# A change to a kernel

A Trainium2 kernel in raw Bass. Each change is traced through the code before it is run; then its result is given, and at the end why.

## The inputs

From the reference program:

~~~python
D_MODEL = 1024
BATCH = 1
SEQ = 512
DEPTH = 1
CTX_LEN = 256
GRID_W = 64
N_HEADS = 16
N_KV_HEADS = 4
GROUP = N_HEADS // N_KV_HEADS
HEAD_DIM = D_MODEL // N_HEADS
ATTN_WIDTH = N_HEADS * HEAD_DIM
KV_WIDTH = N_KV_HEADS * HEAD_DIM
WINDOW = 128
Q_BLOCK = 128
ROPE_BASE = 10000.0
CONV_WIDTH = D_MODEL
CONV_SIZE = 3
N_EXPERTS = 16
EXPERT_FF = D_MODEL
CAPACITY_FACTOR = 2
N_MOD = 6
IN_WIDTH = ATTN_WIDTH + 2 * KV_WIDTH + 3 * CONV_WIDTH + 2 * D_MODEL
EPS = 1e-6
NEG_INF = -1e30
GMLP_WIDTH = 768
GMLP_GROUPS = 4
GMLP_GROUP_DIM = GMLP_WIDTH // GMLP_GROUPS
GMLP_CHUNK = 128
HEAD_DIM_2 = 64
HEADS_PER_GROUP = 4
DILATED_GROUPS = ((128, 1), (512, 4), (2048, 16))
N_ATTN_GROUPS = 3
N_ATTN_HEADS = N_ATTN_GROUPS * HEADS_PER_GROUP
ATTN_WIDTH_2 = N_ATTN_HEADS * HEAD_DIM_2
ATTN_OUT_WIDTH = HEADS_PER_GROUP * HEAD_DIM_2
ATTN_BLOCK = 128
ROPE_THETA = 500000.0
ROT_DIM = HEAD_DIM_2 // 4
N_BRANCHES = 2
D_FF = 2816
CONV_WIDTH_2 = 3
_drawn_inputs = setup_inputs
def setup_inputs(seed=0):
    out = dict(first_inputs(seed))
    for name, value in second_inputs(seed + 1).items():
        if name != "x":
            out[name + "_2"] = value
    return out
def setup_inputs(seed=0):
    import zlib
    import numpy as np
    out = dict(_drawn_inputs(seed))
    spreads = {}
    factors = {'ctx': 3.696,
     'norm1_g': 5.212,
     'attn_sink': 8.0,
     'norm2_g': 6.415,
     'mix_norm_g_2': 4.801,
     'gmlp_norm_g_2': 8.0,
     'ffn_norm_g_2': 11.121,
     'conv_b_2': 31.946,
     'final_norm_g_2': 8.07}
    for name, (base, spread) in spreads.items():
        noise = np.random.default_rng([zlib.crc32(name.encode()), seed]).standard_normal(out[name].shape)
        drawn = base * np.exp(spread * noise) if base else spread * noise
        out[name] = jnp.asarray(drawn.astype(out[name].dtype))
    for name, factor in factors.items():
        out[name] = (out[name] * factor).astype(out[name].dtype)
    return out
~~~

## The kernel

This version passes the check below. Parts that the changes do not touch are left out, as marked.

~~~python
from contextlib import ExitStack
import numpy as np
import concourse.bass as bass
from concourse import mybir
P = 128
T = 512
D = 1024
L = 256
NE = 16
CAP = 64
FF = 2816
F32 = mybir.dt.float32
F32R = mybir.dt.float32r
BF16 = mybir.dt.bfloat16
I32 = mybir.dt.int32
ALU = mybir.AluOpType
ACT = mybir.ActivationFunctionType
AX = mybir.AxisListType
TWO_PI_INV = 0.15915494309189535
MAGIC = 12582912.0
C_COS, C_SIN, C_IOTA, C_FREQ, C_SIGN, C_ID = 0, 512, 1024, 1088, 1089, 1090
C_END = C_ID + 128
M_PREV, M_NEXT, M_ID = 0, 128, 256
# ... lines 24 to 26 left out
def two_pi_parts():
    parts, rest = [], 2.0 * np.pi
    for shift in (9, 21, 33):
        p = np.floor(rest * 2.0**shift) / 2.0**shift
        parts.append(float(p))
        rest -= p
    parts.append(float(np.float32(rest)))
    return parts
class Queues:
    def __init__(self, nc, ctx):
        self.nc = nc
        self.eng = {"pe": nc.tensor, "act": nc.scalar, "dve": nc.vector, "pool": nc.gpsimd, "sp": nc.sync}
        self.items = {k: [] for k in self.eng}
        self.sem = {k: ctx.enter_context(nc.semaphore(f"s_{k}")) for k in ("pe", "act", "dve", "pool")}
        self.count = {k: 0 for k in self.sem}
        self.seen = {k: {} for k in self.eng}
        self.ctx = ctx
        self.n_sems = 0
    def wait(self, e, tokens):
        for t in tokens:
            if t is None:
                continue
            if isinstance(t, list):
                self.wait(e, t)
                continue
            name, sem, value = t
            if self.seen[e].get(name, 0) >= value:
                continue
            self.seen[e][name] = value
            self.items[e].append(lambda sem=sem, value=value, e=e: self.eng[e].wait_ge(sem, value))
    def op(self, e, fn, *tokens, inc=True):
        self.wait(e, tokens)
        if inc:
            self.count[e] += 1
            sem = self.sem[e]
            self.items[e].append(lambda: fn(self.eng[e]).then_inc(sem, 1))
            return (e, sem, self.count[e])
        self.items[e].append(lambda: fn(self.eng[e]))
        return None
    def new_sem(self, name):
        return [name, self.ctx.enter_context(self.nc.semaphore(name)), 0]
    def dma(self, e, out, in_, s, *tokens):
        self.wait(e, tokens)
        s[2] += 16
        value, sem = s[2], s[1]
        self.items[e].append(lambda: self.eng[e].dma_start(out, in_).then_inc(sem, 16))
        return (s[0], sem, value)
    def load(self, out, in_, token):
        self.items["sp"].append(lambda: self.eng["sp"].dma_start(out, in_).then_inc(token[1], 16))
    def emit(self, e):
        for f in self.items[e]:
            f()
def build(nc, a, out):
    with ExitStack() as top:
        q = Queues(nc, top)
        sc = ExitStack()
        def sb(name, cols, dt=F32, stack=top, parts=P):
            return stack.enter_context(nc.sbuf_tensor(name, [parts, cols], dt))
        ps = top.enter_context(nc.psum_tensor("ps", [P, 8 * 512], F32))
        def bank(b, lo=0, hi=512):
            return ps[:, b * 512 + lo:b * 512 + hi]
        free = {b: None for b in range(8)}
        def mm(o, l, r, start, stop, *tokens, inc=False):
            return q.op("pe", lambda e: e.matmul(o, l, r, start=start, stop=stop, skip_group_check=True),
                        *tokens, inc=inc)
        def tr(o, i, ident, *tokens, inc=False):
            return q.op("pe", lambda e: e.transpose(o, i, ident), *tokens, inc=inc)
        def act(o, i, f, *tokens, bias=None, scale=None, accum=None):
            kw = {}
            if bias is not None:
                kw["bias"] = bias
            if scale is not None:
                kw["scale"] = scale
            if accum is not None:
                kw["accum_out"] = accum
            return q.op("act", lambda e: e.activation(o, i, f, **kw), *tokens)
        def tt(o, x, y, op, *tokens, e="dve"):
            return q.op(e, lambda g: g.tensor_tensor(o, x, y, op), *tokens)
        def ts(o, x, s1, s2, op0, op1, *tokens, e="dve"):
            return q.op(e, lambda g: g.tensor_scalar(o, x, s1, s2, op0, op1), *tokens)
        def ts1(o, x, s1, op0, *tokens, e="dve"):
            return q.op(e, lambda g: g.tensor_scalar(o, x, s1, None, op0), *tokens)
        def stt(o, x, s, y, op0, op1, *tokens):
            return q.op("dve", lambda g: g.scalar_tensor_tensor(o, x, s, y, op0, op1), *tokens)
        def cp(o, x, *tokens, e="dve"):
            return q.op(e, lambda g: g.tensor_copy(o, x), *tokens)
        NS = 4
# ... lines 114 to 118 left out
            def __init__(self, src, nk, cols, slot, after):
                self.src, self.nk, self.cols, self.slot = src, nk, cols, slot
                self.after = after
                sem = slot[1]
                sem[2] += 16
                self.token = (sem[0], sem[1], sem[2])
                self.raw = slot[0][:, 0:nk * cols].rearrange("p (k n) -> p k n", n=cols)
                self.released = None
                self.split = None
                self.steps = prepare_steps(self)
        def slab(src, nk, cols, pool=None, after=None):
            use = pool or slots
            s = Slab(src, nk, cols, use[slab.n % len(use)], after)
            slab.n += 1
            last = slab.last.get(s.slot[1][0])
            s.prev = last
            slab.last[s.slot[1][0]] = s
            slabs.append(s)
            return s
        slab.n = 0
        slab.last = {}
        def rows(w, k0, nk, c0, nc_):
            return w[k0 * P:(k0 + nk) * P, c0:c0 + nc_].rearrange("(k p) n -> p k n", p=P)
        wsp = []
        wfree = [None, None]
        state = {"nsplit": 0}
        def prepare(s):
            for _ in s.steps:
                pass
# ... lines 148 to 164 left out
        def advance():
            soon[:] = [g for g in soon if next(g, soon) is not soon]
        def ahead(s):
            prepare(s)
            k = plan.index(s)
            if k + 1 < len(plan) and slabs.index(plan[k + 1]) <= slabs.index(s) + 3:
                prepare(plan[k + 1])
        lb = {"banks": [0, 1], "n": 0}
        def next_bank():
            b = lb["banks"][lb["n"] % len(lb["banks"])]
            lb["n"] += 1
            return b
        late = []
        def flush():
            run = late[:]
            late.clear()
            for f in run:
                f()
        def lin_t(*args):
            for _ in lin_steps(*args):
                pass
# ... lines 186 to 203 left out
        def lin_steps(parts, hh, hl, N, evac, *tokens):
# ... lines 205 to 210 left out
            for n, s in enumerate(parts):
                ahead(s)
                hi, lo, tok, i = s.split
                for m in range(nm):
# ... lines 215 to 217 left out
                    for k in range(s.nk):
# ... lines 219 to 223 left out
                        mm(o, hi[:, k, c], hl[:, base + k, 0:N], False, False)
                        t = mm(o, lo[:, k, c], hh[:, base + k, 0:N], False, last,
                               inc=last or (k == s.nk - 1 and m == nm - 1))
                    if m == nm - 1:
# ... lines 228 to 233 left out
        def lin_units(s, hh, hl, N, evac, *tokens):
            prepare(s)
            hi, lo, tok, i = s.split
            n = plan.index(s) + 1
            near = n < len(plan) and slabs.index(plan[n]) <= slabs.index(s) + 3
            if near and s in early:
                soon.append(plan[n].steps)
            for m in range(s.cols // P):
# ... lines 242 to 244 left out
                for k in range(s.nk):
                    g = [t[k] if isinstance(t, dict) else t for t in tokens]
                    mm(o, hi[:, k, c], hh[:, k, 0:N], k == 0, False, free[b], tok, *g)
                    mm(o, hi[:, k, c], hl[:, k, 0:N], False, False)
                    t = mm(o, lo[:, k, c], hh[:, k, 0:N], False, k == s.nk - 1, inc=k == s.nk - 1)
                    if k == s.nk - 1:
                        wfree[i] = t
# ... lines 252 to 258 left out
        def lin_n(s, hh, hl, toks, evac, *tokens):
            ahead(s)
            hi, lo, tok, i = s.split
            for n, cols in enumerate(toks):
                b = next_bank()
                o = bank(b, 0, s.cols)
                for k in range(s.nk):
                    w = (free[b], tok) if k == 0 else ()
                    g = [t[k] if isinstance(t, dict) else t for t in tokens]
                    mm(o, hh[:, k, cols], hi[:, k, :], k == 0, False, *w, *g)
                    mm(o, hl[:, k, cols], hi[:, k, :], False, False)
                    t = mm(o, hh[:, k, cols], lo[:, k, :], False, k == s.nk - 1, inc=k == s.nk - 1)
                free[b] = evac(n, o, t)
            wfree[i] = t
# ... lines 273 to 290 left out
        tb = sb("tb", 1540)
        state["tb"] = None
        X = sb("X", 4096)
        x_d = nc.dram_tensor("x_spill", (P, 4096), F32, kind="Internal").ap()
# ... lines 295 to 307 left out
        KR = sb("KR", 8192, F32R, sc1)
        M = sb("M", 4096, F32, sc1)
        A = sb("A", 4096, F32, sc1)
        V = sb("V", 1536, F32, sc1)
# ... lines 312 to 315 left out
        H = sb("H", 8192, F32R, sc1)
        Hh = H[:, 0:4096].rearrange("p (c t) -> p c t", t=T)
        Hl = H[:, 4096:8192].rearrange("p (c t) -> p c t", t=T)
        def vec_rows(s, dst, *vs):
            r = 0
            t = None
            for v in vs:
                n = v.shape[0]
                t = q.dma("act", dst[r:r + n, :], v, s)
                r += n
            return t
        def r128(v):
            return v.rearrange("(a p) -> a p", p=P)
# ... lines 329 to 348 left out
        free[0] = t_vt1
# ... lines 350 to 356 left out
        def mod_slab(s, n):
# ... lines 358 to 361 left out
            s.released = t
            t = cp(mrow[:, :], ps[0:2, b * 512:b * 512 + 256], t, state.get("mrow"))
            for h in range(2):
                t2 = tr(bank(b, 256 + 2 * h, 258 + 2 * h), mrow[:, h * P:(h + 1) * P], ident[0:2, 0:2], t,
                        inc=h == 1)
            state["mrow"] = t2
            for h in range(2):
                c = 2 * n + h
                t = ts1(modv[:, c, :], bank(b, 256 + 2 * h, 258 + 2 * h), bmod[:, c:c + 1], ALU.add, t2)
            free[b] = t
            return t
        sums = []
        def mod_late(s, n):
            i = n % 2
            o = acc2[:, i * 256:i * 256 + 256]
            t = ts1(o, s.raw[:, 0, :], cTv[:, 0, 0:1], ALU.mult, s.token, t_c, state.get(("acc2", i)))
            for k in range(1, 8):
                t = stt(o, s.raw[:, k, :], cTv[:, k, 0:1], o, ALU.mult, ALU.add, t)
                if k == 7:
                    s.released = t
                if k % 2:
                    yield
            def pe():
                for h in range(2):
                    t2 = mm(bank(5, 256 + h, 257 + h), o[:, h * P:(h + 1) * P], onesrow[:, 0:1], True, True, t,
                            free[5], t_onesrow, inc=h == 1)
                state[("acc2", i)] = t2
                state["mod"] = tt(modv[:, 2 * n:2 * n + 2, 0], bank(5, 256, 258), bmod[:, 2 * n:2 * n + 2], ALU.add,
                                  t2, free[5])
                free[5] = [state["mod"], free[5]] if free[5] else state["mod"]
            sums.append(pe)
        def to_t(src, ntile, dst, t_in):
            for c in range(8):
                b = next_bank()
                for i in range(ntile):
                    t = tr(bank(b, i * P, (i + 1) * P), src[:, i, c * P:(c + 1) * P], ident,
                           *((free[b], t_in, t_id) if i == 0 else ()), inc=i == ntile - 1)
                if c % 2:
                    t = cp(dst[:, c, :], bank(b, 0, ntile * P), t)
                else:
                    t = act(dst[:, c, :], bank(b, 0, ntile * P), ACT.Copy, t)
                t_dst[c] = free[b] = t
        class Norm:
            def __init__(self, b, acc, N=T, weights=None, bufs=None, e="dve", after=None):
                self.b, self.N, self.g, self.n, self.e = b, N, weights, 0, e
                self.acc = acc
                self.bufs = bufs or [tb[:, 0:512], tb[:, 512:1024]]
                after = after or state["tb"]
                self.tok = {0: after, 1: after}
                self.sum = after
            def add(self, c, x, *tokens):
                i = self.n % 2
                o = self.acc if self.n == 0 else self.bufs[i][:, 0:self.N]
                sc_ = None if self.g is None else self.g[:, c:c + 1]
                t = act(o, x, ACT.Square, *tokens, self.sum if self.n == 0 else self.tok[i], scale=sc_)
                self.square, self.squared = o, t
                if self.n:
                    t = self.tok[i] = tt(self.acc, self.acc, o, ALU.add, t, self.sum, e=self.e)
                self.sum = t
                self.n += 1
            def mean(self):
                self.last = mm(bank(self.b, 0, self.N), ones[:, :], self.acc, True, True, self.sum, t_ones,
                               free[self.b], inc=True)
                return self.last
            def root(self, rs, mean=True):
                if mean:
                    self.mean()
                t = act(rs, bank(self.b, 0, self.N), ACT.Sqrt, self.last, t_eps, bias=epst[:, :])
                free[self.b] = t
                self.done = q.op("dve", lambda e: e.reciprocal(rs, rs), t)
                self.rs = rs
        def apply(norm, src, gA, evac, *tokens, dst=None):
            N = norm.N
            last = {0: norm.tok[0], 1: norm.tok[1]}
            for c in range(8):
                o = dst[:, c, :] if dst is not None else tb[:, (c % 2) * 512:(c % 2) * 512 + N]
                t = stt(o, src[:, c, 0:N], gA[:, c:c + 1], norm.rs, ALU.mult, ALU.mult, norm.done, *tokens,
                        last[c % 2])
                state["apply"] = t
                last[c % 2] = evac(c, o, t)
            state["tb"] = [last[0], last[1]]
        def split_to(hh, hl, done, gB=None, after=None):
            def f(c, o, t):
                N = o.shape[-1]
                if gB is not None:
                    t = act(o, o, ACT.Identity, t, bias=gB[:, c:c + 1])
                t1 = act(hh[:, c, 0:N], o, ACT.Copy, t, after)
                t2 = tt(hl[:, c, 0:N], o, hh[:, c, 0:N].bitcast(F32), ALU.subtract, t, t1, after, e="pool")
                done[c] = t2
                return t2
            return f
        w_mod, w_in = a["w_mod"][0], a["w_in"][0]
        s_mod = [slab(rows(w_mod, 0, 8, 256 * n, 256), 8, 256) for n in range(8)]
        def sp_slab(w, k0, nk, c0, ncols=256):
            s = slab(rows(w, k0, nk, c0, ncols), nk, ncols)
            plan.append(s)
            return s
# ... lines 459 to 461 left out
        def q_slab(g, m):
            s_q[g, m] = sp_slab(w_in, 0, 8, 256 * g + P * m, P)
        def mod2_slab():
            n = 8 + len(s_mod2)
            s_mod2.append(slab(rows(w_mod, 0, 8, 256 * n, 256), 8, 256))
# ... lines 467 to 486 left out
        for c in range(8):
            nctx.add(c, ctxT[:, c, :], t_ctxT[c])
            if c % 4 == 3:
                mod_slab(s_mod[2 + c // 4], 2 + c // 4)
        nctx.root(tb2[:, 0:L])
        state["tb"] = [nctx.tok[0], nctx.tok[1]]
        to_t(xtok, 4, Xv, t_x)
        t_xT = dict(t_dst)
        nx = Norm(7, tb[:, 1024:1536])
        for c in range(8):
            nx.add(c, Xv[:, c, :], t_xT[c])
            if c % 2:
                t_mod = mod_slab(s_mod[4 + c // 2], 4 + c // 2)
        nx.root(tb[:, 1024:1536])
        state["tb"] = [nx.tok[0], nx.tok[1]]
        sh1, csh1 = modv[:, 0:8, 0], modv[:, 0:8, 1]
        t = stt(gA1[:, :], modv[:, 8:16, 0], 1.0, n1g, ALU.add, ALU.mult, t_mod)
        t_gA = stt(gAc[:, :], modv[:, 8:16, 1], 1.0, n1g, ALU.add, ALU.mult, t_mod)
        t = tr(bank(5, 0, 112), vrow2[0:112, :], ident[0:112, 0:112], t_vec2, inc=True)
        t_vt2 = cp(vt2[:, :], bank(5, 0, 112), t)
        free[5] = t_vt2
        mixg, ffng, fin2g = vt2[:, 0:8], vt2[:, 8:16], vt2[:, 16:24]
        cw2, cb2 = vt2[:, 24:90], vt2[:, 90:112]
        prepare(s_ck)
        prepare(s_cv)
        t_ch = {}
        nctx.tok = nx.tok
        apply(nctx, ctxT, gAc, split_to(Hh, Hl, t_ch, csh1), t_gA)
        t_nctx = state["apply"]
# ... lines 516 to 519 left out
        Q = KR[:, 6144:8192].rearrange("p (i t) -> p i t", t=T)
        Vx = V[:, 0:1024].rearrange("p (a n) -> p a n", n=256)
        Vc = V[:, 1024:1536].rearrange("p (a n) -> p a n", n=256)
        def twice(src, hi, lo, m, N, t):
            tr_ = tbr[:, 0:N]
            t0 = act(tr_, src, ACT.Copy, t, state.get("tbr"))
            for par in range(2):
                g = 2 * m + par
                r = slice(64 * par, 64 * par + 64)
                for half in (slice(0, 64), slice(64, 128)):
                    t1 = act(hi[half, g, :], src[r, :], ACT.Copy, t)
                    t2 = tt(lo[half, g, :], src[r, :], tr_[r, :].bitcast(F32), ALU.subtract, t0)
            state["tbr"] = t2
            return [t1, t2]
        t_kc = []
        def ev_ck(m, o, t):
            s = tb[:, 0:L]
            t = act(s, o, ACT.Copy, t, state["tb"])
            state["tb"] = twice(s, KCh, KCl, m, L, t)
            t_kc.append(state["tb"])
            return t
        lin_wide(s_ck, Hh, Hl, L, ev_ck, t_ch)
        def ev_cv(n, o, t):
            return cp(Vc[:, n, :], o, t)
# ... lines 544 to 546 left out
        t_h = {}
        nx.tok = {0: state["tb"], 1: state["tb"]}
        apply(nx, Xv, gA1, split_to(Hh, Hl, t_h, sh1, after=t_ctx_done), t_gA)
        state["tb2"] = t_nctx
# ... lines 551 to 553 left out
        def rope(o, t, cos, sin, mask, after):
            u, w = tb2[:, 0:512], tb2[:, 512:1024]
            t1 = q.op("dve", lambda e: e.stream_shuffle(w, o, mask), t, after)
            t2 = tt(u, o, cos, ALU.mult, t, t_cst, after)
            t3 = tt(w, w, sin, ALU.mult, t1, t_cst, e="pool")
            t4 = tt(u, u, w, ALU.add, t2, t3, e="pool")
            return u, t4, t2
        t_kx = []
        def ev_k(m, o, t):
            u, t4, t2 = rope(o, t, cosT, sinT, half_turn, state.get("tb2"))
            state["tb2"] = twice(u, Kh, Kl, m, T, t4)
            t_kx.append(state["tb2"])
            return t2
# ... lines 567 to 580 left out
        def scores(g, b, jj, t_q):
            lo_, hi_ = max(0, b - 1) * P, min(4, b + 2) * P
            W = hi_ - lo_
# ... lines 584 to 588 left out
            for i in range(2):
# ... lines 590 to 596 left out
                qa = Q[:, idx, b * P:(b + 1) * P]
                mm(S0, qa, Kh[:, g, lo_:hi_], True, False, t_q, t_kx, free[2 + 2 * i], free[3])
                mm(S0, qa, Kl[:, g, lo_:hi_], False, False)
                if b > 0:
                    mm(ps[:, w0:w0 + P], idb, mk[:, M_PREV:M_PREV + P], False, b == 3, t_mask)
                if b < 3:
                    mm(ps[:, w0 + W - P:w0 + W], idb, mk[:, M_NEXT:M_NEXT + P], False, True, t_mask)
                mm(S1, qa, KCh[:, g, :], True, False, t_kc, free[3])
                t = mm(S1, qa, KCl[:, g, :], False, True, inc=True)
                state["scores"] = state["scores", jj] = t
                S_[i] = (h, ps[:, min(w0, c0):min(w0, c0) + W + 256])
# ... lines 608 to 621 left out
        def normalise(job):
            g, b, jj, pn, lo_, nch, t_pn = job
            base, W, pb = 8 * pn, nch * P, pbuf[pn]
            for i in range(2):
                su, es = sm[:, 32 + base + i:33 + base + i], sm[:, 48 + base + i:49 + base + i]
                t = tt(su, su, es, ALU.add, t_pn[i])
                t = q.op("dve", lambda e, su=su: e.reciprocal(su, su), t)
                t_pn[i] = ts1(pb[:, i, 0:W + 256], pb[:, i, 0:W + 256], su, ALU.mult, t, e="dve")
        def turn_p(job):
            g, b, jj, pn, lo_, nch, t_pn = job
# ... lines 632 to 671 left out
        def between(g):
            t_u = {}
            def ev_u(m, o, t):
                t_u[m] = act(us[:, m, :], o, ACT.Copy, t, t_tb0, prev.get(("z", m)))
                return t_u[m]
            def ev_c(m, o, t):
                c = 2 * g + m
                y = yf[:, c, :]
                t1 = tt(z[:, 1:513], o, us[:, m, :], ALU.mult, t, t_u[m], t_z0, zst["free"])
                prev[("z", m)] = t1
                t = ts1(y, z[:, 0:512], cw[:, c:c + 1], ALU.mult, t1, t_spill)
                t = stt(y, z[:, 1:513], cw[:, 8 + c:9 + c], y, ALU.mult, ALU.add, t)
                t = stt(y, z[:, 2:514], cw[:, 16 + c:17 + c], y, ALU.mult, ALU.add, t)
                prev[("s", m)] = zst["free"] = t
                return t1
            def ev_b(m, o, t):
                c = 2 * g + m
                t_y[c] = tt(yf[:, c, :], yf[:, c, :], o, ALU.mult, t, prev[("s", m)])
                return t_y[c]
# ... lines 691 to 697 left out
        def q_units(g, m):
            def ev_q(_, o, t):
                u, t4, t2 = rope(o, t, cosT, sinT, half_turn, state.get("tb2"))
                def parts():
                    yield
                    t0 = act(tbr[:, :], u, ACT.Copy, t4, state.get("tbr"), scale=0.125)
                    for par in range(2):
                        r = slice(64 * par, 64 * par + 64)
                        i = 2 * m + par
                        t1 = act(Q[0:64, i, :], u[r, :], ACT.Copy, t4, state.get(("scores", m)), scale=0.125)
                    yield
                    for par in range(2):
                        r = slice(64 * par, 64 * par + 64)
                        i = 2 * m + par
                        t3 = stt(Q[64:128, i, :], u[r, :], 0.125, tbr[r, :].bitcast(F32), ALU.mult, ALU.subtract,
                                 t0, state.get(("scores", m)))
                    state["tbr"] = t3
                    state["tb2"] = [t1, t3]
# ... lines 716 to 719 left out
        def mods():
            for n in range(16):
                yield from mod_late(s_mod2[n], 8 + n)
        def fills():
            mod_steps, n = mods(), 0
            for g in range(4):
                for _ in between(g):
                    if n % 2 == 0:
                        next(mod_steps, None)
                    n += 1
                    yield
            for _ in mod_steps:
                pass
# ... lines 733 to 739 left out
        for g in range(4):
            for n in range(8):
# ... lines 742 to 749 left out
                for f in sums:
                    f()
                sums.clear()
                scored = new
                next(fill, None)
# ... lines 755 to 758 left out
        for f in sums:
            f()
        sums.clear()
        flush()
        values(turned)
# ... lines 764 to 777 left out
        def gate_pair(sl, hh, hl, toks, put, Hh=Hh, Hl=Hl, hook=None):
            for n in range(len(sl)):
                t_g = {}
                def ev_g(m, o, t):
                    t_g[m] = act(sg[:, m, :], o, ACT.Sigmoid, t, state.get("tb"), prev.get(("sg", m)))
                    return t_g[m]
                def ev_p(m, o, t):
                    t, prev[("sg", m)] = put(2 * n + m, o, sg[:, m, :], t, t_g[m])
                    return t
# ... lines 787 to 791 left out
        def put_first(c, o, s, t, tg):
            t_m[c] = tt(Mv[:, c, :], o, s, ALU.mult, t, tg, t_conv)
            return t_m[c], t_m[c]
        gate_pair(s_gc, yh, yl, t_ys, put_first)
        t_gc = wfree[s_gc[3][1].split[3]]
        t_mod = state["mod"]
        t_gA2 = stt(gA2[:, :], modv[:, 32:40, 0], 1.0, n2g, ALU.add, ALU.mult, t_mod)
        g1c, sh2, g2c = modv[:, 16:24, 0], modv[:, 24:32, 0], modv[:, 40:48, 0]
        t_o = {}
# ... lines 801 to 804 left out
        def split_m(c):
            t1 = act(Hh[:, c, :], Mv[:, c, :], ACT.Copy, state["h_done"], t_m[c])
            t_mh[c] = tt(Hl[:, c, :], Mv[:, c, :], Hh[:, c, :].bitcast(F32), ALU.subtract, t1)
# ... lines 808 to 812 left out
        def trig():
            t = cp(ang, posi, t_pos, t_o[7])
            t = ts1(ang, ang, cst[:, C_FREQ:C_FREQ + 1], ALU.mult, t, t_cst)
            yield
            t = ts1(tn, ang, TWO_PI_INV, ALU.mult, t)
            yield
            t = ts1(tn, tn, MAGIC, ALU.add, t)
            yield
            t = ts1(tn, tn, MAGIC, ALU.subtract, t)
            yield
            t = ts(nh, tn, 1.0 / 2048, MAGIC, ALU.mult, ALU.add, t)
# ... lines 824 to 828 left out
            for cpart in two_pi_parts():
                for nn in (nh, nl):
                    t = stt(ang, nn, -cpart, ang, ALU.mult, ALU.add, t)
                    yield
            t = ts(ang, ang, float(np.float32(3.1415925)), float(np.float32(-3.1415925)), ALU.min, ALU.max, t)
# ... lines 834 to 837 left out
            t_cs = act(cos2, tn, ACT.Sin, t1, state["tb2"])
            t_sn = ts1(sin2, sin2, cst[:, C_SIGN:C_SIGN + 1], ALU.mult, t_cs)
            angles["t"] = [t_cs, t_sn]
        angles = {}
        trig_steps = trig()
        def put_second(c, o, s, t, tg):
            t = tt(s, o, s, ALU.mult, t, tg)
            for _ in range(4):
                next(trig_steps, None)
            t_m[c] = tt(Mv[:, c, :], Mv[:, c, :], s, ALU.add, t)
            if c > 5:
                split_m(c)
            return t, t_m[c]
        def last_gate():
            state["h_done"] = wfree[s_ga[3][0].split[3]]
            for c in range(6):
                split_m(c)
# ... lines 855 to 862 left out
        HT = sb("HT", 8192, F32R, sc2)
# ... lines 864 to 870 left out
        XE = sb("XE", 4096, F32, sc2)
        G = sb("G", 2048, F32R, sc2)
        hs = sb("hs", 1024, F32, sc2)
        hT = sb("hT", 1024, F32, sc2)
        Y = sb("Y", 2048, F32, sc2)
        gr = sb("gr", 512, F32, sc2)
        GT = sb("GT", 1024, F32, sc2)
# ... lines 878 to 889 left out
        def xslab(w, k0):
            slot, after = turns[xn["n"] % len(turns)]
            xn["n"] += 1
            return slab(rows(w, k0, 2, 0, 1024), 2, 1024, pool=[slot], after=after)
# ... lines 894 to 916 left out
        def turn_x(c):
            b = 4 + c % 2
            for i in range(4):
                t = tr(bank(b, i * P, (i + 1) * P), Xv[:, c, i * P:(i + 1) * P], ident, t_X[c], free[b], inc=i == 3)
            v = bank(b).rearrange("p (i d) -> p i d", d=P)
            hi, lo = (h[:, :, c * P:(c + 1) * P] for h in htv)
            t0 = act(hi, v, ACT.Copy, t, t_ga)
            rt["ht"] = free[b] = tt(lo, v, hi.bitcast(F32), ALU.subtract, t0, t_ga)
            rt["lg"] = mm(ps[0:16, 6 * 512:7 * 512], wrgv[:, c, :], Xv[:, c, :], c == 0, c == 7, t_wrg,
                          free[6], inc=c == 7)
        for n in range(4):
            def ev_o(m, o, t):
                c = 2 * n + m
                t_X[c] = stt(Xv[:, c, :], o, g1c[:, c:c + 1], Xv[:, c, :], ALU.mult, ALU.add, t, t_reload)
                n2.add(c, Xv[:, c, :], t_X[c])
                late.append(lambda: turn_x(c))
                return t_X[c]
            lin_t([s_wo[n]], Hh, Hl, T, ev_o, t_mh)
        t_p1 = wfree[s_wo[3].split[3]]
        last_p1.append(t_p1)
        n2.mean()
        flush()
        rs = tb[:, 1024:1536]
        n2.root(rs, mean=False)
        t_ht = rt["ht"]
        lgT = Y[0:16, 0:512]
        t = tt(lgT, ps[0:16, 6 * 512:7 * 512], rs[0:16, :], ALU.mult, rt["lg"], n2.done, last_p1)
        free[6] = t
        t = ts1(lgT, lgT, lbias, ALU.add, t, t_lb)
        b = 4
        for i in range(4):
# ... lines 948 to 953 left out
        free[b] = t
# ... lines 955 to 961 left out
        for i in range(4):
            t2 = tr(bank(5, i * P, (i + 1) * P), rs[:, i * P:(i + 1) * P], ident, n2.done, free[5], inc=i == 3)
        t3 = act(rth[:, :], bank(5), ACT.Copy, t2, last_p1)
        wk = [XE[0:16, 2048:2560], XE[0:16, 2560:3072]]
# ... lines 966 to 968 left out
        free[6] = t
        for r in range(8):
            src, dst = wk[r % 2], wk[(r + 1) % 2]
            t = q.op("dve", lambda e, src=src: e.max(m8, src), t)
            t = q.op("dve", lambda e, src=src, dst=dst: e.match_replace(dst, m8, src, -1.0), t)
        t = ts1(sel, wk[0], 0.0, ALU.is_lt, t)
        t = q.op("dve", lambda e: e.tensor_tensor_scan(slo, onesrow[0:16, :], sel, 0.0, ALU.mult, ALU.add), t,
                 t_onesrow)
# ... lines 977 to 982 left out
        free[6] = t_slt
# ... lines 984 to 989 left out
        def onehot(o, e0, ne, *tokens):
            return tt(o, iota.unsqueeze(1).unsqueeze(1).to_broadcast([P, 4, ne, 64]),
                      slt3[:, :, e0:e0 + ne].unsqueeze(3).to_broadcast([P, 4, ne, 64]), ALU.is_equal, t_slt, *tokens)
        def gather(part4):
            n = part4 % 2
            Gq = G[:, n * 1024:(n + 1) * 1024].rearrange("p (i n) -> p i n", n=256)
            tg = onehot(G[:, n * 1024:(n + 1) * 1024].rearrange("p (i e j) -> p i e j", e=4, j=64), 4 * part4, 4,
                        last_p1, t_Gf.get(part4 - 2))
            b = next_bank()
            for i in range(4):
# ... lines 1000 to 1003 left out
            for c in range(8):
# ... lines 1005 to 1010 left out
                o = XEb[n][:, c, :]
                free[b] = stt(o, bank(b, 0, 256), gA2[:, c:c + 1], Rs, ALU.mult, ALU.mult, t, t_r,
                              t_e.get(4 * part4 - 5), t_slt)
                t_xe[part4, c] = act(o, o, ACT.Identity, free[b], bias=sh2[:, c:c + 1])
            t_R[0] = [free[b]]
# ... lines 1016 to 1020 left out
        def gate_rows(pr):
            g4 = gr[:, :].rearrange("p (i e j) -> p i e j", e=2, j=64)
            t0 = onehot(g4, 2 * pr, 2, gr_st["free"])
            t0 = tt(g4, g4, af3[:, :, 2 * pr:2 * pr + 2].unsqueeze(3).to_broadcast([P, 4, 2, 64]), ALU.mult, t0)
            def pe():
                for i in range(4):
                    t = tr(bank(7, i * P, (i + 1) * P), gr[:, i * P:(i + 1) * P], ident, t0, free[7], inc=i == 3)
                gr_st["free"] = t
                gated[pr] = free[7] = cp(GT[:, (pr % 2) * 512:(pr % 2) * 512 + 512], bank(7), t, last_p1,
                                         gr_st.get(pr - 2))
            return pe
        Yv = [Y[:, 0:1024], Y[:, 1024:2048]]
# ... lines 1033 to 1058 left out
        def turn(e, t2):
            n = e % 2
            for c in range(4):
                t = tr(bank(4, c * P, (c + 1) * P), hsv[n][:, c * P:(c + 1) * P], ident, t2, free[4], inc=c == 3)
            hs_free[n] = t
            t = cp(hT[:, n * 512:(n + 1) * 512], bank(4), t, hT_free[n])
            free[4] = t
            return t
# ... lines 1067 to 1084 left out
        def combine(pr, bs=(7,), hook=None):
            for c in range(8):
                b = bs[c % len(bs)]
                t = mm(bank(b), Yv[pr % 2][:, c * P:(c + 1) * P], GT[:, (pr % 2) * 512:(pr % 2) * 512 + 512], True, True,
                       t_Y[pr], gated[pr], free[b],
                       inc=True)
                free[b] = t_X2[c] = stt(Xv[:, c, :], bank(b), g2c[:, c:c + 1], Xv[:, c, :], ALU.mult, ALU.add, t)
                flush()
                if hook:
                    hook(c)
            Y_free[pr % 2] = gr_st[pr] = t
# ... lines 1096 to 1104 left out
            tb_ = expert(2 * pr + 1)
            gates()
            tB = turn(2 * pr + 1, tb_)
            down(pr, [tA, tB])
        t_d7 = hT_free[0]
        sc2.close()
        sc3 = ExitStack()
        w_in2 = a["w_in_2"][0]
        wsp[:] = [[sb(f"wsq{i}{h}", 2048, F32R, sc3) for h in "hl"] for i in range(2)]
        wfree[:] = [t_Gf[3], t_Gf[3]]
        H = sb("H2", 8192, F32R, sc3)
        Hh = H[:, 0:4096].rearrange("p (c t) -> p c t", t=T)
        Hl = H[:, 4096:8192].rearrange("p (c t) -> p c t", t=T)
        def sp3(w, k0, nk, c0, ncols=256):
            s = slab(rows(w, k0, nk, c0, ncols), nk, ncols, pool=slots)
            plan.append(s)
            return s
        s_u = [sp3(w_in2, 0, 8, 256 * n) for n in range(3)]
        s_va = [sp3(w_in2, 0, 8, 768 + 256 * n) for n in range(3)]
        s_g0 = [(sp3(w_in2, 0, 8, 3840 + 256 * n), sp3(a["w_branch_a_2"][0], 0, 6, 256 * n)) for n in range(4)]
        s_v2 = [sp3(w_in2, 0, 8, 3072 + 256 * n) for n in range(3)]
        s_qk2, s_g1 = [], []
        for jj in range(2):
            s_qk2.append([[sp3(w_in2, 0, 8, o + 256 * g + 128 * jj, 128) for o in (1536, 2304)] for g in range(3)])
            early.extend(s for pair in s_qk2[jj] for s in pair)
            s_g1 += [sp3(w_in2, 0, 8, 4864 + 256 * n) for n in (2 * jj, 2 * jj + 1)]
        s_bb = sp3(a["w_branch_b_2"][0], 0, 2, 0, 1024)
        s_wo2 = [sp3(a["w_out_2"][0], 0, 8, 256 * n) for n in range(4)]
        s_up, s_dn = [], []
        wup, wdn = a["w_up_2"][0], a["w_down_2"][0]
        for half in range(2):
            o0 = 1408 * half
            ups = []
            for n in range(6):
                w = 256 if n < 5 else 128
                ups.append((sp3(wup, 0, 8, o0 + 256 * n, w), sp3(wup, 0, 8, FF + o0 + 256 * n, w)))
            s_up.append(ups)
            s_dn.append([(sp3(wdn, 11 * half, 6, 256 * n), sp3(wdn, 11 * half + 6, 5, 256 * n)) for n in range(4)])
        state["tb"] = [sil_free[0], sil_free[1]]
        nf = Norm(0, tb[:, 1024:1536], e="pool")
        wacc = onesrow[:, :]
        fsq = small[:, 112:120]
        t_fsq = tt(fsq, fng, fng, ALU.mult)
        wsum = [t_slo, t_fsq]
        t_Xr = {}
        def squares(c):
            nf.add(c, Xv[:, c, :], t_X2[c])
            if c:
                wsum[:] = [stt(wacc, nf.square, fsq[:, c:c + 1], wacc, ALU.mult, ALU.add, nf.squared, wsum[:])]
            else:
                wsum[:] = [ts1(wacc, nf.square, fsq[:, c:c + 1], ALU.mult, nf.squared, wsum[:])]
            nf.sum = nf.tok[c % 2] = [nf.sum, wsum[0]]
            t_Xr[c] = nf.squared
        combine(7, (7, 4, 2, 3), squares)
        t_p2 = Y_free[1]
        state["tb"] = [nf.tok[0], nf.tok[1]]
        rs1, rs2 = tb[:, 1024:1536], onesrow[:, :]
        next(s_u[0].steps)
        t_wm = mm(bank(1), ones[:, :], wacc, True, True, wsum, t_ones, free[1], inc=True)
        nf.mean()
        v = hs[:, 0:512]
        t = ts(v, bank(0), 1e-6, 1e-12, ALU.mult, ALU.add, nf.last, hs_free[0], hs_free[1])
        free[0] = t
        t = free[1] = tt(rs2, v, bank(1), ALU.add, t, t_wm)
        t = act(rs2, rs2, ACT.Sqrt, t)
        next(s_u[0].steps)
        t_rs2 = q.op("dve", lambda e: e.reciprocal(rs2, rs2), t)
        nf.root(rs1, mean=False)
        t_rs1 = nf.done
        p2 = [t_p2, t_X2[7], nf.last, t_rs2]
        last_slot = {}
        lb["banks"] = [0, 1, 2, 3, 4, 5, 6, 7]
        gg = gA1
        t_gg = tt(gg[:, :], fng, mixg, ALU.mult, t_rs2)
        t_h = {}
        nf.rs, nf.done = rs2, t_rs2
        prepare(s_u[0])
        prepare(s_u[1])
        apply(nf, Xv, gg, split_to(Hh, Hl, t_h, after=p2), t_gg)
        t_N = {}
        for c in range(8):
            t_N[c] = stt(Xv[:, c, :], Xv[:, c, :], fng[:, c:c + 1], rs1, ALU.mult, ALU.mult, state["apply"], t_Xr[c],
                          t_rs1)
        state["tb"].append(t_N[7])
        scm = ExitStack()
        M2 = sb("M2", 4096, F32, scm)
        Mv = M2[:, :].rearrange("p (c t) -> p c t", t=T)
        scy = ExitStack()
        yah = sb("yah", 3072, F32R, scy)
        yal = sb("yal", 3072, F32R, scy)
        yahv = yah[:, :].rearrange("p (c t) -> p c t", t=T)
        yalv = yal[:, :].rearrange("p (c t) -> p c t", t=T)
        scg = ExitStack()
        ug = sb("ug", 3072, F32, scg)
        vg = sb("vg", 3072, F32, scg)
        gb = sb("gb", 768, F32, scg)
        ws = sb("ws", 512, F32, scg)
        wsT = sb("wsT", 512, F32, scg)
        bs = sb("bs", 512, F32, scg)
        s_g = q.new_sem("s_g")
        t_gl = q.dma("act", gb[:, :], a["gmlp_norm_g_2"].to_broadcast([P, 768]), s_g, p2)
        t_gl = q.dma("act", ws[:, :].rearrange("p (g s) -> p g s", s=P), a["w_spatial_2"][0].rearrange("g t s -> t g s"), s_g)
        t_gl = q.dma("act", bs[:, :], a["b_spatial_2"].rearrange("o g t -> o (g t)").to_broadcast([P, 512]), s_g)
        t_ws = []
        for g in range(4):
            t_ws.append(q.op("pool", lambda e, g=g: e.affine_select(
                out=ws[:, g * P:(g + 1) * P], in_=ws[:, g * P:(g + 1) * P], compare_op=ALU.is_ge, fill=0.0,
                base=0, pattern=[[-1, 128]], channel_multiplier=1), t_gl))
        ugv = ug[:, :].rearrange("p (c t) -> p c t", t=T)
        vgv = vg[:, :].rearrange("p (i d) -> p i d", d=768)
        t_u = {}
        for n in range(3):
            def ev_gu(m, o, t):
                c = 2 * n + m
                t_u[c] = act(ugv[:, c, :], o, ACT.Gelu, t, p2)
                return t_u[c]
            if n:
                lin_t([s_u[n]], Hh, Hl, T, ev_gu, t_h)
            else:
                lin_wide(s_u[n], Hh, Hl, T, ev_gu, t_h)
        b = next_bank()
        for g in range(4):
            t = tr(bank(b, g * P, (g + 1) * P), ws[:, g * P:(g + 1) * P], ident, t_ws[g], free[b], inc=g == 3)
        t_wsT = cp(wsT[:, :], bank(b), t, p2)
        free[b] = t_wsT
        t_v = {}
        for n in range(3):
            def ev_gv(i, o, t):
                t_v[i] = act(vgv[:, i, 256 * n:256 * n + 256], o, ACT.Gelu, t, p2)
                return t_v[i]
# ... lines 1235 to 1237 left out
        for i in range(4):
# ... lines 1239 to 1241 left out
            t = q.op("dve", lambda e, i=i: e.reciprocal(rv[:, i:i + 1], rv[:, i:i + 1]), t)
            t_vn[i] = stt(vgv[:, i, :], vgv[:, i, :], rv[:, i:i + 1], gb[:, :], ALU.mult, ALU.mult, t, t_gl)
        t_ya = {}
        tbf = {}
        for c in range(6):
# ... lines 1247 to 1256 left out
            for p0, np_, dg in pieces:
                g = 2 * (c // 3) + dg
                r = slice(p0, p0 + np_)
                tm.append(tt(o[r, :].rearrange("p (i t) -> p i t", t=P), bank(b)[r, :].rearrange("p (i t) -> p i t", t=P),
                             bs[r, g * P:(g + 1) * P].unsqueeze(1).to_broadcast([np_, 4, P]), ALU.add, t, t_gl,
                             t_vn[3], tbf.get(c % 2)))
            free[b] = tm
            t0 = tbf[c % 2] = tt(ugv[:, c, :], ugv[:, c, :], o, ALU.mult, tm, t_u[c])
# ... lines 1265 to 1267 left out
        scg.close()
        prev.clear()
        t_m = {}
        def put_a(c, o, s, t, tg):
            t_m[c] = tt(Mv[:, c, :], o, s, ALU.mult, t, tg, p2)
            return t_m[c], t_m[c]
# ... lines 1274 to 1277 left out
        m2_d = nc.dram_tensor("m2_spill", (P, 4096), F32, kind="Internal").ap()
# ... lines 1279 to 1304 left out
        def rope2(o, t):
            w, u = tb[:, 0:512], tb[:, 512:1024]
            t1 = q.op("dve", lambda e: e.stream_shuffle(w, o, turn8), t, ropes["tb"], t_gm)
            t2 = tt(u, o, cos2, ALU.mult, t, ropes["tb"], t_cs)
            t3 = tt(w, w, sin2, ALU.mult, t1, t_sn, e="pool")
            t4 = tt(u, u, w, ALU.add, t2, t3, e="pool")
            return u, t4, t2
# ... lines 1312 to 1327 left out
        def queries(g, o, t):
            u, t4, t2 = rope2(o, t)
            def parts():
# ... lines 1331 to 1336 left out
                for i in range(2):
                    r = slice(64 * i, 64 * i + 64)
                    t3 = stt(q2v[64:128, g, i, :], u[r, :], 0.125, tbr2[r, :].bitcast(F32), ALU.mult, ALU.subtract,
                             t0, ropes["scores"], t_gm)
                ropes["tb"], ropes["tbr"] = [t1, t3], t3
# ... lines 1342 to 1363 left out
        def scores2(r, jj):
            for i in range(2):
                s0, s1 = (4 * 512, 3 * 512 + 256) if i else (2 * 512, 3 * 512)
                S0 = ps[:, s0:s0 + 512]
                qa = q2v[:, 0, i, r:T:4]
                mm(S0, qa, k2hv[:, 0, i, :], True, False, t_qk, free[2 + 2 * i], free[3])
                mm(S0, qa, k2lv[:, 0, i, :], False, False)
                mm(S0, idb2[:, :], mk2[:, M2_0 + 3 - r:M2_0 + 515 - r], False, True, t_mask2, t_idb2)
                for g in (1, 2):
                    S1 = ps[:, s1 + (g - 1) * P:s1 + g * P]
                    qa = q2v[:, g, i, r:T:4]
                    mm(S1, qa, k2hv[:, g, i, r:T:4], True, False)
                    mm(S1, qa, k2lv[:, g, i, r:T:4], False, False)
                    mo = M2_1 if g == 1 else M2_2
                    t = mm(S1, idb2[:, :], mk2[:, mo:mo + P], False, True, inc=g == 2)
            ropes["scores"] = t
            t_pn = []
            S_ = [ps[:, 1024:1792], ps[:, 1792:2560]]
# ... lines 1382 to 1385 left out
            for i in range(2):
                n = 6 * (r % 2) + i
                mx, nm, su = small[:, 96 + n:97 + n], small[:, 98 + n:99 + n], small[:, 100 + n:101 + n]
                t = ts1(nm, mx, -1.0, ALU.mult, t, used2["p", r % 2])
                t1 = act(ppv[r % 2][:, i, :], S_[i], ACT.Exp, t, used2["p", r % 2], bias=nm, accum=su)
                free[2 + 2 * i] = free[3] = t1
                t_pn.append(t1)
            return t_pn
        def normalise2(r, t_pn):
            for i in range(2):
                n = 6 * (r % 2) + i
                su = small[:, 100 + n:101 + n]
                t = q.op("dve", lambda e, su=su: e.reciprocal(su, su), t_pn[i])
                t_pn[i] = ts1(ppv[r % 2][:, i, :], ppv[r % 2][:, i, :], su, ALU.mult, t)
            return t_pn
        def turn2(r, t_pn):
# ... lines 1402 to 1427 left out
        def gates1():
            for n in range(4):
                def ev(m, o, t):
                    c = 2 * n + m
                    t_sg1[c] = act(sg1[:, c, :], o, ACT.Sigmoid, t, t_xs)
                    return t_sg1[c]
                yield from lin_units(s_g1[n], Hh, Hl, T, ev)
# ... lines 1435 to 1465 left out
        for _ in fill:
            pass
        prepare(s_bb)
        values2(*turned)
        turned = scored[:2] + (turn2(scored[0], scored[2]),)
        prepare(s_wo2[0])
        values2(*turned)
        t_sc = ropes["scores"]
# ... lines 1474 to 1481 left out
        MH = sb("MH", 8192, F32R, scm)
# ... lines 1483 to 1486 left out
        def put_b(c, o, t):
            s_ = sg1[:, c, :]
            t0 = tt(s_, o, s_, ALU.mult, t, t_sg1[c])
            t = tt(s_, Mv[:, c, :], s_, ALU.add, t0, t_mr)
            t1 = act(mh[:, c, :], s_, ACT.Copy, t, p3)
            t_mh[c] = tt(ml[:, c, :], s_, mh[:, c, :].bitcast(F32), ALU.subtract, t1, p3, e="pool")
            return t0
# ... lines 1494 to 1500 left out
            def ev_o2(m, o, t):
                c = 2 * n + m
                t_X3[c] = tt(Xv[:, c, :], o, Xv[:, c, :], ALU.add, t, t_reload)
                n3.add(c, Xv[:, c, :], t_X3[c])
                return t_X3[c]
# ... lines 1506 to 1510 left out
        t_h3 = {}
        n3.root(tb[:, 1024:1536])
        apply(n3, Xv, ffng, split_to(Hh, Hl, t_h3, after=t_ga), t_X3[7])
        scm.close()
# ... lines 1515 to 1523 left out
        t_a0 = q.op("pool", lambda e: e.memset(av[:, :, 0:2], 0.0), t_wo2)
        prev.clear()
        hf_free = t_wo2
        for half in range(2):
            t_hf = {}
            for n in range(6):
                def ev_a(m, o, t):
                    c = 11 * half + 2 * n + m
                    z = av[:, m, :]
                    t0 = act(z[:, 2:514], o, ACT.Copy, t, t_a0, prev.get(("cv", m)), t_wo2)
                    y = acv[:, m, :]
                    t = ts1(y, z[:, 0:512], cw2[:, c:c + 1], ALU.mult, t0, prev.get(("g", m)), t_wo2)
                    t = stt(y, z[:, 1:513], cw2[:, 22 + c:23 + c], y, ALU.mult, ALU.add, t)
                    t = stt(y, z[:, 2:514], cw2[:, 44 + c:45 + c], y, ALU.mult, ALU.add, t)
                    prev[("cv", m)] = t
                    prev[("a", m)] = act(y, y, ACT.Gelu, t, bias=cb2[:, c:c + 1])
                    return t0
                def ev_v(m, o, t):
                    c = 2 * n + m
                    y = acv[:, m, :]
                    t0 = tt(y, y, o, ALU.mult, t, prev[("a", m)])
                    t1 = act(hfhv[:, c, :], y, ACT.Copy, t0, hf_free)
                    t2 = tt(hflv[:, c, :], y, hfhv[:, c, :].bitcast(F32), ALU.subtract, t1, hf_free)
                    prev[("g", m)] = t2
                    t_hf[c] = t2
                    return t0
# ... lines 1550 to 1553 left out
                def ev_d(m, o, t):
                    c = 2 * n + m
                    t_X3[c] = tt(Xv[:, c, :], o, Xv[:, c, :], ALU.add, t, state["apply"])
                    if half:
                        n4.add(c, Xv[:, c, :], t_X3[c])
                    return t_X3[c]
# ... lines 1560 to 1565 left out
        def ev_last(c, o, t):
            t_F[c] = t
            return t_F[c]
        n4.root(tb[:, 1024:1536])
        apply(n4, Xv, fin2g, ev_last, t_X3[7], n4.sum, dst=Xv)
        tk_out = []
        for c0 in (0, 4):
# ... lines 1573 to 1596 left out
        def _(e):
            q.emit("sp")
        @block.scalar
        def _(e):
            q.emit("act")
        @block.vector
        def _(e):
            q.emit("dve")
        @block.gpsimd
        def _(e):
            q.emit("pool")
        @block.tensor
        def _(e):
            q.emit("pe")
def constants():
# ... lines 1612 to 1620 left out
    a[:, C_COS:C_COS + 512] = np.tile(cos.T, (2, 1))
    a[:, C_SIN:C_SIN + 512] = np.tile((sin * sign).T, (2, 1))
# ... lines 1623 to 1642 left out
def kernel(**inputs):
    import concourse.bacc as _bacc
    from concourse.bass_utils import run_bass_kernel_spmd as _run
    nc = _bacc.Bacc("TRN2", target_bir_lowering=False, num_devices=1)
    arrays, aps = {}, {}
    for name, x in list(inputs.items()) + list(constants().items()):
        x = np.ascontiguousarray(x)
        arrays[f"in_{name}"] = x
        aps[name] = nc.dram_tensor(f"in_{name}", x.shape, mybir.dt.from_np(x.dtype), kind="ExternalInput").ap()
    out = nc.dram_tensor("out_0", (1, T, D), F32, kind="ExternalOutput").ap()
# ... lines 1653 to 1656 left out
~~~

## The check

Each version is built for the chip and then run in the instruction-level simulator with its race detector on. The run must end, and the outputs must be finite and agree with the reference within bounds. A version can fail by a data race, a semaphore race, a deadlock, NaN or inf, wrong values, a read of memory that it has not written, or a refusal by the build. The simulator fills memory that was never written with NaN and refuses most reads of bytes that still belong to an earlier tile.

## Change 1, to the kernel above

~~~diff
--- before.py
+++ after.py
@@ -1147,30 +1147,39 @@
         t_fsq = tt(fsq, fng, fng, ALU.mult)
         wsum = [t_slo, t_fsq]
         t_Xr = {}
+        behind, wdone = [], {}
         def squares(c):
+            for f in behind:
+                f()
+            behind.clear()
+            nf.tok[c % 2] = [nf.tok[c % 2], wdone.get(c - 2)]
+            if c == 1:
+                nf.sum = [nf.sum, wdone[0]]
             nf.add(c, Xv[:, c, :], t_X2[c])
-            if c:
-                wsum[:] = [stt(wacc, nf.square, fsq[:, c:c + 1], wacc, ALU.mult, ALU.add, nf.squared, wsum[:])]
-            else:
-                wsum[:] = [ts1(wacc, nf.square, fsq[:, c:c + 1], ALU.mult, nf.squared, wsum[:])]
-            nf.sum = nf.tok[c % 2] = [nf.sum, wsum[0]]
-            t_Xr[c] = nf.squared
+            sq, t_sq = nf.square, nf.squared
+            def weighted():
+                if c:
+                    wsum[:] = [stt(wacc, sq, fsq[:, c:c + 1], wacc, ALU.mult, ALU.add, t_sq, wsum[:])]
+                else:
+                    wsum[:] = [ts1(wacc, sq, fsq[:, c:c + 1], ALU.mult, t_sq, wsum[:])]
+                wdone[c] = wsum[0]
+            behind.append(weighted)
+            t_Xr[c] = t_sq
         combine(7, (7, 4, 2, 3), squares)
+        behind[0]()
         t_p2 = Y_free[1]
-        state["tb"] = [nf.tok[0], nf.tok[1]]
+        state["tb"] = [nf.tok[0], nf.tok[1], wsum[0]]
+        nf.tok = {0: state["tb"], 1: state["tb"]}
         rs1, rs2 = tb[:, 1024:1536], onesrow[:, :]
         next(s_u[0].steps)
         t_wm = mm(bank(1), ones[:, :], wacc, True, True, wsum, t_ones, free[1], inc=True)
         nf.mean()
         v = hs[:, 0:512]
         t = ts(v, bank(0), 1e-6, 1e-12, ALU.mult, ALU.add, nf.last, hs_free[0], hs_free[1])
-        free[0] = t
         t = free[1] = tt(rs2, v, bank(1), ALU.add, t, t_wm)
         t = act(rs2, rs2, ACT.Sqrt, t)
         next(s_u[0].steps)
         t_rs2 = q.op("dve", lambda e: e.reciprocal(rs2, rs2), t)
-        nf.root(rs1, mean=False)
-        t_rs1 = nf.done
         p2 = [t_p2, t_X2[7], nf.last, t_rs2]
         last_slot = {}
         lb["banks"] = [0, 1, 2, 3, 4, 5, 6, 7]
@@ -1179,8 +1188,9 @@
         t_h = {}
         nf.rs, nf.done = rs2, t_rs2
         prepare(s_u[0])
-        prepare(s_u[1])
         apply(nf, Xv, gg, split_to(Hh, Hl, t_h, after=p2), t_gg)
+        nf.root(rs1, mean=False)
+        t_rs1 = nf.done
         t_N = {}
         for c in range(8):
             t_N[c] = stt(Xv[:, c, :], Xv[:, c, :], fng[:, c:c + 1], rs1, ALU.mult, ALU.mult, state["apply"], t_Xr[c],
~~~

### Trace

1. The diff, hunk by hunk.
 - `behind, wdone` are new Python state. `squares(c)` now runs the weighted accumulation of tile c-1 at the start of call c. It touches `wacc` (`onesrow`), `fsq`, the `tb` buffers and `nf.acc` (tb 1024:1536).
 - `nf.tok` and `nf.sum` take `wdone` tokens instead of `wsum`.
 - After `combine`, `behind[0]()` runs the last one. `state["tb"]` gains `wsum[0]`, and `nf.tok` is set from it.
 - `free[0] = t` after `ts(v, bank(0), ...)` is dropped.
 - `nf.root(rs1, mean=False)` and `t_rs1` move behind `apply(nf, ...)`. They touch bank 0 and tb 1024:1536.
 - `prepare(s_u[1])` before `apply` goes.

2. Closures. Is `c` late-bound, so that every `weighted` sees the last tile? `weighted` is defined inside `squares(c)`, whose `c`, `sq` and `t_sq` are locals of that call. Each closure keeps its own tile. `behind` is emptied by `behind.clear()` and then holds one entry. After call 7 it holds only weighted(7), which `behind[0]()` runs once. All eight tiles are summed, in order 0..7.

3. Trip c=0. `behind` is empty. `nf.tok[0] = [after, None]`, and `wait` skips None and descends into lists. `nf.add` has n=0, so ACT writes Square into `self.acc` after `self.sum` = `after`. `sq` is acc itself. No weighted op exists yet.

4. Trip c=1. weighted(0) is issued on DVE: `ts1(wacc, sq, ...)`, waiting for `t_sq`, `t_slo` and `t_fsq`. It reads acc. The Pool add of this trip overwrites acc: `tt(self.acc, self.acc, o, ALU.add, t, self.sum, e=self.e)`. Can it overtake the DVE read? `if c == 1: nf.sum = [nf.sum, wdone[0]]` runs before `nf.add`, and `wdone[0]` was just filled. The Pool waits for it, so the read comes first. The Square of this trip goes to `bufs[1]` under `tok[1] = [after, None]`, the original guard of that buffer.

5. Trips c=2 and c=3. At c=2 weighted(1) reads `bufs[1]` and sets `wdone[1]`. Square(2) writes `bufs[0]`, whose guard is `after` plus `wdone[0]`; trip 0 never used that buffer. At c=3 weighted(2) is issued, and Square(3) overwrites `bufs[1]`. Its guard is the Pool add of trip 1 plus `wdone.get(1)`. Both readers of the old contents are waited for.

6. Middle and last trips. At c=5, `bufs[1]` is rewritten after the Pool add of 3 and `wdone[3]`, set at the start of call 4. At c=7, `wdone[5]` was set at the start of call 6. In general `wdone[c-2]` exists one call earlier, so `.get` returns None only for c=0 and 1. Pool's in-place sum chains through `self.sum = t`, and the DVE chain on `wacc` waits for `wsum[:]`, the previous op's completion.

7. Could the lag make a cycle? DVE order is X2 update c, weighted(c-1), X2 update c+1. weighted(c-1) waits for Square(c-1) on ACT. That waits for X2 update c-1, the Pool add of c-3 and weighted(c-3), all issued earlier. The matmuls of `combine` wait for `free[b]`, set by the stt ops, not for the squares. No edge points forward.

8. After the loop. `t_wm` reads `wacc` with `wsum`, now the token of weighted(7). `nf.mean()` waits for `self.sum`, the Pool add of 7. `apply` writes tb 0:1024 in halves and starts with `last = norm.tok`. Tiles 6 and 7 lie there, read by Pool adds 6 and 7 and weighted(6) and (7). `state["tb"]` holds both Pool tokens and `wsum[0]`, and DVE completion counts cover weighted(6) by the chain. That closes the reuse. `apply` then assigns a new `state["tb"]` list, so the later append makes no self-containing list in `nf.tok`.

9. Bank 0. With `free[0] = t` gone, who protects the DVE read by `ts(v, bank(0), ...)` from the next writer? No printed op writes bank 0 before `nf.root` sets `free[self.b] = t`; `apply` and `split_to` use no PSUM. The root's Sqrt follows `act(rs2, rs2, ACT.Sqrt, t)` on ACT, which waited for the tt, which waited for `ts`. So DVE and ACT reads of bank 0 are kept apart, and a matmul that waits for the root's token comes after both. The Trainium skill's PSUM page counts even read against read on one bank as a collision, and that wait excludes it.

10. `rs1` region. Moved `root` writes tb 1024:1536, the accumulator. Its readers are the mean matmul, covered by `self.last`, weighted(0), ordered through Pool add 1 into the mean, and the in-place Pool adds, which the mean waits for. `apply` uses only `(c % 2) * 512` up to 1024, so it does not meet this range.

11. Does `apply` see the right root? `nf.rs, nf.done = rs2, t_rs2` is set before it, and the recorded lambdas hold AP values. Moved `root` changes `nf.done` and `nf.rs` afterwards. `t_rs1 = nf.done` follows it and each `t_N[c]` waits for `t_rs1`, `state["apply"]` and `t_Xr[c]`. X is overwritten after `apply` and the squares have read it. weighted does not read X.

12. Recycled sc2 memory. H2 writes wait for `p2`, including `t_rs2`, which covers the last read of `v` in hs. `p2` never depended on the moved root. Its members are unchanged.

13. `prepare(s_u[1])`. Is that slab's split lost? `lin_t([s_u[1]], ...)` reaches `lin_steps`, whose printed `ahead(s)` calls `prepare(s)` before reading `s.split`. The body of `lin_wide` and of `prepare_steps` is left out. On printed lines, preparation is only later, and s_u[0] still goes first, so split-buffer order is kept. `wfree[1]` is still its guard. This slab's own load, waiting for its slot, depends on earlier slabs, not on this one, so no cycle is visible.

14. Operands. No instruction form is new: DVE still reads SBUF tiles with a `[P,1]` scalar, ACT reads PSUM and writes fp32 SBUF. No allocation changes, so there is no space question.

15. Weighing. The riskiest new access is weighted(0) reading the accumulator late, against Pool's first add; `nf.sum = [nf.sum, wdone[0]]` closes it. Second is reuse of tb by `apply`, closed by `wsum[0]` in `state["tb"]`. The remaining doubt is how the unprinted `lin_wide` treats a slab not yet prepared. The arithmetic and its order are unchanged. The forecast is a pass.

Verdict before the run: it passes the check (chance of passing: 91 in 100).

### Result

The version passed the check.

## Why change 1 passed

A near version failed with a data race:

~~~text
RaceCondition: Single-core race (core 0)
WRITE(tb) without proper synchronization with prior op READ(tb) which is DVE instruction #1001, but this WRITE is only synchronized with DVE instructions through #1000.
Prior Instruction I-4595 : DVE TensorScalarPtr wait:S[s_dve]>=998 out=[dt.float32@onesrow_set:[[512, 128], [1, 512]]] in=[dt.float32@tb_set+1024:[[1540, 128], [1, 512]], dt.float32@small_set+112:[[192, 128], [1, 1]]] op0=AluOpType.mult reverse0=False op1=AluOpType.bypass reverse1=False apply_transpose=False is_tensor_scalar_addr=False is_scalar_tensor_tensor=False is_tensor_tensor_scan=False negate_second_output=False  update:S[s_dve]++1
[cut]
~~~

From that version to this one:

~~~diff
--- before.py
+++ after.py
@@ -1153,4 +1153,7 @@
                 f()
             behind.clear()
+            nf.tok[c % 2] = [nf.tok[c % 2], wdone.get(c - 2)]
+            if c == 1:
+                nf.sum = [nf.sum, wdone[0]]
             nf.add(c, Xv[:, c, :], t_X2[c])
             sq, t_sq = nf.square, nf.squared
@@ -1162,6 +1165,4 @@
                 wdone[c] = wsum[0]
             behind.append(weighted)
-            nf.tok[(c + 1) % 2] = [nf.tok[(c + 1) % 2], wdone.get(c - 1)]
-            nf.sum = [nf.sum, wdone.get(c - 1)] if c == 1 else nf.sum
             t_Xr[c] = t_sq
         combine(7, (7, 4, 2, 3), squares)
~~~

The weak point is the first tile. `nf.add` at n=0 writes its square straight into `self.acc`, tb 1024:1536, and the delayed `weighted` for c=0 still has to read it. That read is issued on DVE at the start of call 1, after X2 update 1. In the same call Pool runs `tt(self.acc, self.acc, o, ALU.add, t, self.sum, e=self.e)` over those bytes.

`nf.sum = [nf.sum, wdone[0]]`, placed before `nf.add`, makes Pool wait for the read. Before change 1, `nf.sum = nf.tok[c % 2] = [nf.sum, wsum[0]]` gave that protection.

The near version added `wdone.get(c - 1)` to `nf.sum` at c == 1 only after `nf.add` had recorded the Pool add. The message names the prior read: a DVE TensorScalarPtr reading `tb_set+1024` and writing `onesrow_set`, which is the `ts1` for c=0. It is DVE #1001. The write is covered only through #1000, likely X2 update 1, reached through the square on ACT. The message does not name the writer; it is likely the Pool add of call 1.

The alternating buffers were guarded in both versions. The deciding rule, from code and message, is that a token does not protect an instruction by joining its wait list after that instruction was recorded.

The trace in hindsight. The forecast was right. Step 4 decided it: it found the Pool overwrite of the accumulator and the token placed before `nf.add`, the very wait whose late placement fails in the near version. Steps 5, 6 and 8 close the buffer reuse with the right tokens. Step 13 rested partly on the left-out bodies of `lin_wide` and `prepare_steps`; the pass settles in the simulator that preparing `s_u[1]` later is harmless there. It also settles there the bank 0 doubt of step 9. No chip run is shown.

To carry over. When a read of a shared accumulator is deferred past its producer, check that the read's token exists and joins the next writer's wait list before that writer is recorded, and treat the first trip separately where it uses the accumulator itself as its buffer.
